# A change to a kernel

A Trainium2 kernel in Tile. Each change is traced through the code before it is run; then its result is given, and at the end why.

## The reference

~~~python
import jax, jax.numpy as jnp
from jax import lax
import numpy as np
D_MODEL = 2048
BATCH = 1
SEQ = 512
DEPTH = 1
CHUNK = 64
PLE_DIM = 256
EPS = 1e-6
ATT_HEAD_DIM = 64
ATT_WIDTH = D_MODEL // 2
ATT_HEADS = ATT_WIDTH // ATT_HEAD_DIM
BAND_CHUNKS = 9
MAX_REL_DIST = 256
GLA_HEADS = 4
GLA_WIDTH = D_MODEL // 2
GLA_DV = GLA_WIDTH // GLA_HEADS
GLA_KEY_WIDTH = GLA_WIDTH // 2
GLA_DK = GLA_KEY_WIDTH // GLA_HEADS
GLA_GATE_RANK = 16
GLA_GATE_TAU = 16.0
MIX_WIDTH = ATT_WIDTH + GLA_WIDTH
IN_SPLITS = (ATT_WIDTH, ATT_WIDTH, ATT_WIDTH,
             GLA_KEY_WIDTH, GLA_KEY_WIDTH,
             GLA_WIDTH, GLA_WIDTH,
             GLA_GATE_RANK)
IN_PROJ_WIDTH = sum(IN_SPLITS)
D_FF = 5632
CONV_WIDTH = 3
kernel_name = "hybrid_chunked_attn_gla_convffn_ple"
def rms_norm(x, w):
    xf = x.astype(jnp.float32)
    y = xf * lax.rsqrt(jnp.mean(xf * xf, axis=-1, keepdims=True) + EPS)
    return (y * w.astype(jnp.float32)).astype(x.dtype)
def split_cols(t, sizes):
    idx = [int(v) for v in np.cumsum(sizes)[:-1]]
    return jnp.split(t, idx, axis=-1)
def rel_pos_bias(table):
    q_idx = jnp.arange(CHUNK) + (BAND_CHUNKS - 1) * CHUNK
    k_idx = jnp.arange(BAND_CHUNKS * CHUNK)
    dist = jnp.clip(q_idx[:, None] - k_idx[None, :], -MAX_REL_DIST, MAX_REL_DIST) + MAX_REL_DIST
    return table[:, dist]
def chunked_band_attention(q, k, v, bias_table):
    B, T, H, hd = q.shape
    nc = T // CHUNK
    pad = (BAND_CHUNKS - 1) * CHUNK
    band = BAND_CHUNKS * CHUNK
    k_pad = jnp.pad(k, ((0, 0), (pad, 0), (0, 0), (0, 0)))
    v_pad = jnp.pad(v, ((0, 0), (pad, 0), (0, 0), (0, 0)))
    bias = rel_pos_bias(bias_table).astype(jnp.float32)[None]
    key_off = jnp.arange(band) - pad
    q_chunks = q.reshape(B, nc, CHUNK, H, hd).transpose(1, 0, 2, 3, 4)
    scale = hd ** -0.5
    neg = jnp.finfo(jnp.float32).min
    def one_chunk(args):
        c, qc = args
        start = c * CHUNK
        kb = lax.dynamic_slice_in_dim(k_pad, start, band, axis=1)
        vb = lax.dynamic_slice_in_dim(v_pad, start, band, axis=1)
        s = jnp.einsum('bqhd,bkhd->bhqk', qc, kb).astype(jnp.float32) * scale + bias
        valid = (start + key_off) >= 0
        s = jnp.where(valid[None, None, None, :], s, neg)
        pr = jax.nn.softmax(s, axis=-1).astype(vb.dtype)
        return jnp.einsum('bhqk,bkhd->bqhd', pr, vb)
    out = lax.map(one_chunk, (jnp.arange(nc), q_chunks))
    return out.transpose(1, 0, 2, 3, 4).reshape(B, T, H * hd)
def gated_linear_attention(q, k, v, log_a):
    B, T, H, dk = q.shape
    dv = v.shape[-1]
    nc = T // CHUNK
    def to_chunks(t):
        return t.reshape(B, nc, CHUNK, H, t.shape[-1]).transpose(0, 1, 3, 2, 4).astype(jnp.float32)
    qc = to_chunks(q) * (dk ** -0.5)
    kc = to_chunks(k)
    vc = to_chunks(v)
    b = jnp.cumsum(to_chunks(log_a), axis=3)
    b_last = b[:, :, :, -1:, :]
    q_dec = qc * jnp.exp(b)
    k_inv = kc * jnp.exp(-b)
    k_to_end = kc * jnp.exp(b_last - b)
    causal = jnp.tril(jnp.ones((CHUNK, CHUNK), dtype=bool))
    attn = jnp.where(causal, jnp.einsum('bnhid,bnhjd->bnhij', q_dec, k_inv), 0.0)
    o_intra = jnp.einsum('bnhij,bnhjv->bnhiv', attn, vc)
    chunk_update = jnp.einsum('bnhjd,bnhjv->bnhdv', k_to_end, vc)
    chunk_decay = jnp.exp(b_last[:, :, :, 0, :])
    def step(S, xs):
        upd, dec = xs
        return dec[..., None] * S + upd, S
    S0 = jnp.zeros((B, H, dk, dv), jnp.float32)
    _, S_prev = lax.scan(step, S0, (chunk_update.transpose(1, 0, 2, 3, 4),
                                    chunk_decay.transpose(1, 0, 2, 3)))
    S_prev = S_prev.transpose(1, 0, 2, 3, 4)
    o_inter = jnp.einsum('bnhid,bnhdv->bnhiv', q_dec, S_prev)
    o = o_intra + o_inter
    return o.transpose(0, 1, 3, 2, 4).reshape(B, T, H, dv)
def causal_depthwise_conv(u, w, bias):
    T = u.shape[1]
    up = jnp.pad(u, ((0, 0), (CONV_WIDTH - 1, 0), (0, 0)))
    y = bias
    for tap in range(CONV_WIDTH):
        y = y + up[:, tap:tap + T] * w[tap]
    return y
def setup_inputs(seed: int = 0) -> dict:
    key = jax.random.key(seed)
    ks = jax.random.split(key, 20)
    f32 = jnp.float32
    def nrm(k, shape, scale):
        return jax.random.normal(k, shape, f32) * scale
    def gain(k, shape):
        return 1.0 + 0.05 * jax.random.normal(k, shape, f32)
    return {
        "x": nrm(ks[0], (BATCH, SEQ, D_MODEL), 1.0),
        "p": nrm(ks[1], (DEPTH, BATCH, SEQ, PLE_DIM), 1.0),
        "norm_mix_w": gain(ks[2], (DEPTH, D_MODEL)),
        "w_in": nrm(ks[3], (DEPTH, D_MODEL, IN_PROJ_WIDTH), D_MODEL ** -0.5),
        "att_rel_bias": nrm(ks[4], (DEPTH, ATT_HEADS, 2 * MAX_REL_DIST + 1), 0.3),
        "w_gla_gate_up": nrm(ks[5], (DEPTH, GLA_GATE_RANK, GLA_KEY_WIDTH), GLA_GATE_RANK ** -0.5),
        "b_gla_gate": nrm(ks[6], (DEPTH, GLA_KEY_WIDTH), 0.5),
        "gla_norm_w": gain(ks[7], (DEPTH, GLA_DV)),
        "w_out": nrm(ks[8], (DEPTH, MIX_WIDTH, D_MODEL), MIX_WIDTH ** -0.5),
        "norm_ffn_w": gain(ks[9], (DEPTH, D_MODEL)),
        "w_ffn_up": nrm(ks[10], (DEPTH, D_MODEL, 2 * D_FF), D_MODEL ** -0.5),
        "w_ffn_conv": nrm(ks[11], (DEPTH, CONV_WIDTH, 2 * D_FF), CONV_WIDTH ** -0.5),
        "b_ffn_conv": nrm(ks[12], (DEPTH, 2 * D_FF), 0.02),
        "w_ffn_down": nrm(ks[13], (DEPTH, D_FF, D_MODEL), D_FF ** -0.5),
        "norm_ple_w": gain(ks[14], (DEPTH, D_MODEL)),
        "w_ple_gate": nrm(ks[15], (DEPTH, D_MODEL, D_MODEL), D_MODEL ** -0.5),
        "w_ple_proj": nrm(ks[16], (DEPTH, PLE_DIM, D_MODEL), PLE_DIM ** -0.5),
        "final_norm_w": gain(ks[17], (D_MODEL,)),
    }
def reference(x, p, norm_mix_w, w_in, att_rel_bias, w_gla_gate_up, b_gla_gate, gla_norm_w,
              w_out, norm_ffn_w, w_ffn_up, w_ffn_conv, b_ffn_conv, w_ffn_down,
              norm_ple_w, w_ple_gate, w_ple_proj, final_norm_w):
    B, T, _ = x.shape
    for i in range(DEPTH):
        h = rms_norm(x, norm_mix_w[i])
        proj = h @ w_in[i]
        q_a, k_a, v_a, q_g, k_g, v_g, r_g, gate_lr = split_cols(proj, IN_SPLITS)
        hs_a = (B, T, ATT_HEADS, ATT_HEAD_DIM)
        y_a = chunked_band_attention(q_a.reshape(hs_a), k_a.reshape(hs_a), v_a.reshape(hs_a),
                                     att_rel_bias[i])
        gate_logit = (gate_lr @ w_gla_gate_up[i] + b_gla_gate[i]).astype(jnp.float32)
        log_a = (jax.nn.log_sigmoid(gate_logit) / GLA_GATE_TAU).reshape(B, T, GLA_HEADS, GLA_DK)
        o_g = gated_linear_attention(q_g.reshape(B, T, GLA_HEADS, GLA_DK),
                                     k_g.reshape(B, T, GLA_HEADS, GLA_DK),
                                     v_g.reshape(B, T, GLA_HEADS, GLA_DV), log_a)
        o_g = rms_norm(o_g.astype(x.dtype), gla_norm_w[i]).reshape(B, T, GLA_WIDTH)
        y_g = o_g * jax.nn.silu(r_g)
        x = x + jnp.concatenate([y_a, y_g], axis=-1) @ w_out[i]
        h = rms_norm(x, norm_ffn_w[i])
        u = causal_depthwise_conv(h @ w_ffn_up[i], w_ffn_conv[i], b_ffn_conv[i])
        u_gate, u_val = jnp.split(u, 2, axis=-1)
        x = x + (jax.nn.gelu(u_gate) * u_val) @ w_ffn_down[i]
        h = rms_norm(x, norm_ple_w[i])
        g = jax.nn.sigmoid(h @ w_ple_gate[i])
        x = x + g * (p[i] @ w_ple_proj[i])
    return rms_norm(x, final_norm_w)
_drawn_inputs = setup_inputs
def setup_inputs(seed=0):
    import zlib
    import numpy as np
    out = dict(_drawn_inputs(seed))
    spreads = {}
    factors = {'gla_norm_w': 2.707, 'b_ffn_conv': 4.21, 'norm_ple_w': 21.289, 'att_rel_bias': 3.219}
    for name, (base, spread) in spreads.items():
        noise = np.random.default_rng([zlib.crc32(name.encode()), seed]).standard_normal(out[name].shape)
        drawn = base * np.exp(spread * noise) if base else spread * noise
        out[name] = __import__('jax').numpy.asarray(drawn.astype(out[name].dtype))
    for name, factor in factors.items():
        out[name] = (out[name] * factor).astype(out[name].dtype)
    return out
~~~

## The kernel

This version passes the check below. Parts that the changes do not touch are left out, as marked.

~~~python
from contextlib import ExitStack
import concourse.bass as bass
import concourse.tile as tile
from concourse import mybir
from concourse.masks import make_identity
from concourse._compat import with_exitstack
F32 = mybir.dt.float32
F32R = mybir.dt.float32r
I32 = mybir.dt.int32
AF = mybir.ActivationFunctionType
ALU = mybir.AluOpType
P = 128
T = 512
D = 2048
# ... lines 15 to 17 left out
TT = T // P
# ... lines 19 to 31 left out
SHIFT = {"v": 32, "pp": 48}
SPLIT = (P, 2096)
# ... lines 34 to 38 left out
def encoder_block(ctx: ExitStack, tc: tile.TileContext, A, out):
# ... lines 40 to 43 left out
    pg = ctx.enter_context(tc.tile_pool(name="pages", bufs=1))
# ... lines 45 to 81 left out
    def page(ring, name, dt=F32, shape=(P, 1024)):
        tags = rings[ring]
        i = counts.get(ring, 0)
        counts[ring] = i + 1
        tag = tags[i % len(tags)]
        return page_pool(tag).tile(list(shape), dt, tag=tag, name=name)
    late = []
    def page_pool(tag):
        return late[0] if tag in LATE else pg
# ... lines 91 to 109 left out
    def split(dst, src):
        nc.scalar.activation(dst[:, 0, :], src, AF.Copy)
        nc.vector.tensor_tensor(dst[:, 1, :], src, dst[:, 0, :].bitcast(F32), ALU.subtract)
# ... lines 113 to 156 left out
    pairs = [pg.tile([P, 2, T], F32, tag=t, name=f"pair_{t}") for t in PAIR_TAGS]
    def filler(pool, n, name, **kw):
        nc.gpsimd.memset(pool.tile([P, n], F32, tag=name, name=name, **kw), 0.0)
    for i in range(3):
        if i:
            filler(pg, 16, f"fill{i}")
        pg.tile(list(SPLIT), F32R, tag=f"w{i}", name="wfirst")
        pg.tile([P, 1024], F32, tag=f"r{i}", name="rfirst")
# ... lines 165 to 169 left out
    def place(kt, half):
        t = first[kt // 4] if half and kt < 8 else front.x["R11" if kt < 8 else "R22" if half else "R21", kt % 8 // 4]
        return t[:, :, kt % 4 * 256:kt % 4 * 256 + 256]
    def load_input(kt):
        if kt == 0:
            nc.sync.dma_start(cols, A["cols"])
        xt = xslot(kt, f"x0_{kt}")
        nc.sync.dma_start(xt, A["x"][kt])
# ... lines 178 to 180 left out
    def vproj(src, c, evict, begins=False, between=None):
        ps = [psum_mm(f"v{c}_{t}") for t in range(TT)]
        for kp in range(KD // 2):
            xs = []
            if begins and kp > 0:
                xs.append(load_input(2 * kp))
            hi, lo = wtile(src[c, kp], f"wv{c}_{kp}", 2 if begins and kp < 2 else 1,
                           (lambda: xs.append(load_input(0))) if begins and kp == 0 else None)
            if begins:
                xs.append(load_input(2 * kp + 1))
# ... lines 191 to 194 left out
            if between is not None:
                between(kp)
            for j in range(2):
# ... lines 198 to 200 left out
                for t in range(TT):
                    x = place(kt, t // 2)
                    sl = slice(t % 2 * P, t % 2 * P + P)
                    nc.tensor.matmul(ps[t], x[:, 0, sl], wh, start=kt == 0, stop=False)
                    nc.tensor.matmul(ps[t], x[:, 0, sl], wl, start=False, stop=False)
                    nc.tensor.matmul(ps[t], x[:, 1, sl], wh, start=False, stop=kt == KD - 1)
        for t in range(TT):
            evict(t, ps[t])
    def first_stats():
        rstd_tok([acc], D, rtok)
# ... lines 211 to 220 left out
    def store_pair(xd, k, a, b, t=None):
        t = (page("x", "tp") if t is None else t).rearrange("p (o t) -> p o t", o=4)
        a0, a1, b0, b1 = a[:, 0:256], a[:, 256:512], b[:, 0:256], b[:, 256:512]
        ops = dict(R11=a0, R21=b0, R22=b1, N1=t[:, 0, :], T3=t[:, 1, :], N2=t[:, 2, :], T4=t[:, 3, :])
        def store(*names):
            for op in names if xd else ():
                store_operand(xd, op, k, ops[op])
        store("R11", "R21", "R22")
        vec.tensor_tensor(ops["N1"], a0, a1, ALU.subtract)
        store("N1")
        vec.tensor_tensor(ops["T3"], b1, a1, ALU.subtract)
        store("T3")
        vec.scalar_tensor_tensor(ops["N2"], ops["N1"], -1.0, b1, ALU.mult, ALU.subtract)
        store("N2")
        vec.scalar_tensor_tensor(ops["T4"], ops["N2"], -1.0, b0, ALU.mult, ALU.subtract)
        store("T4")
        return ops
    X_TAGS = [(op, g) for op in ("R11", "R21", "N2", "N1", "T3", "R22", "T4") for g in range(2)]
    def xtile(op, g, name, dt=F32R):
        pool = xa[0] if X_TAGS.index((op, g)) < 6 else xb[0]
        return pool.tile([P, 2, 1024], dt, tag=f"{op}{g}", name=name)
    mixd = operand_scratch("mix", 8)
# ... lines 243 to 248 left out
    class Stage:
        def __init__(self, name, units, kb, xd, weights, after, sums, edge, last=PLAIN, begin=None, begin_at=0,
                     chained=False, pace=None, late=(), single=False, groups=None):
            self.name, self.kb, self.xd, self.weights, self.after = name, kb, xd, weights, after
            self.begin, self.begin_at, self.pace, self.late = begin, begin_at, pace, late
            self.chained, self.tail, self.quarter = chained, [None, None], None
            self.n = (4, kb - 4 - 2 * chained)
            self.x = {}
            n = len(units)
            self.units = [Unit(self, u, last if i >= n - 2 else PLAIN, edge if i < 2 or i >= n - 2 else sums)
                          for i, u in enumerate(units)]
            for i in range(n):
                self.units[i].pos = i
            if single:
                self.groups = [[self.units[i] for i in g] for g in groups or [(i,) for i in range(n)]]
                return
            self.units[0].first = True
            for i in range(2):
                self.units[i].head = i
                self.units[n - 2 + i].last = i
            self.groups = [self.units[:2]] + [[u] for u in self.units[2:-2]] + [self.units[-2:]]
        def load(self, op, g):
            w = self.n[g] * 256
            t = xtile(op, g, f"{self.name}_{op}{g}")
            self.x[op, g] = t
            nc.sync.dma_start(t[:, 1, :w].bitcast(F32), self.xd[op, g][:, :w])
        def split(self, op, g, body=True, tails=(0, 1)):
            w = self.n[g] * 256
            t = self.x[op, g]
            raw = t[:, 1, :w]
            if body:
                act.activation(t[:, 0, :w], raw.bitcast(F32), AF.Copy)
                vec.tensor_tensor(raw, raw.bitcast(F32), t[:, 0, :w].bitcast(F32), ALU.subtract)
            if self.chained and g == 1:
                for i in tails:
                    c, src = slice(512 + 256 * i, 768 + 256 * i), self.tail[i][op]
                    act.activation(t[:, 0, c], src, AF.Copy)
                    vec.tensor_tensor(t[:, 1, c], src, t[:, 0, c].bitcast(F32), ALU.subtract)
    NEEDS = {"own": ("L11", "L12", "S1", "S3", "L22"), "dma": ("L11", "L12", "S1", "S2*", "S3", "L22"), "dve": ("L11", "L12", "L21", "L22", "S1*", "S2*"),
             "s3": ("L11", "L12", "L21", "L22", "S1*", "S2*")}
    class Unit:
        def __init__(self, stage, u, order, sums):
            self.stage, self.u, self.order, self.sums = stage, u, order, sums
            self.first, self.head, self.last = False, None, None
            self.w, self.tag = {}, {}
            self.kind, self.lead = None, self
            if sums in ("own", "dma"):
                self.uses = dict(L11=2, L12=2, S1=2, S2=2, S3=1, L22=1)
                self.made = {"S2", "S4"}
            else:
                self.uses = dict(L11=3, L12=2, S1=2, S2=2, L21=2, L22=2)
# ... lines 300 to 302 left out
            self.left = dict(A=4, B=1, C=2)
# ... lines 304 to 306 left out
    def retire(tag):
        if tag in free:
            free.remove(tag)
        else:
            retired.append(tag)
    def release(tag):
        if tag in retired:
            retired.remove(tag)
        else:
            free.append(tag)
            issue()
    def raw_page(unit, name):
        unit.tag[name] = free.pop(0)
        t = page_pool(unit.tag[name]).tile([P, 1024], F32, tag=unit.tag[name], name=name.lower())
        unit.w[name] = t
        return t
    def made_page(unit, name):
        wanted.remove((unit, name + "*"))
        return raw_page(unit, name)
    def issue():
        kept, i = 0, 0
        while i < len(wanted):
            unit, name = wanted[i]
            if len(free) <= kept:
                return
            if name[-1] == "*":
                kept += 1
# ... lines 334 to 336 left out
            n = unit.stage.kb * P
            t = raw_page(unit, name)[:, :n]
            src = lambda q: unit.stage.weights(unit.u, q)
            if name[0] == "L":
                nc.sync.dma_start(t, src(name))
            else:
                nc.sync.dma_start(t, src("L21"))
                nc.gpsimd.dma_start(t, src("L22" if name == "S1" else "L11"), accum_op=ALU.add)
    def used(unit, name):
        unit.uses[name] -= 1
        if unit.uses[name] == 0:
            release(unit.tag[name])
    def make(unit, name):
# ... lines 350 to 352 left out
        n = unit.stage.kb * P
        w = lambda q: unit.w[q][:, :n]
        if name == "S1":
            vec.tensor_tensor(made_page(unit, "S1")[:, :n], w("L21"), w("L22"), ALU.add)
            used(unit, "L21")
            used(unit, "L22")
            if unit.sums == "s3":
                unit.made.discard("S3")
                nc.gpsimd.dma_start(w("L21"), w("L11"), accum_op=ALU.add)
                used(unit, "L11")
        elif name == "S2":
            make(unit, "S1")
            if unit.sums == "own":
                unit.w["S2"], unit.tag["S2"] = unit.w["L11"], unit.tag["L11"]
                vec.tensor_tensor(w("L11"), w("L11"), w("S1"), ALU.add)
            else:
                vec.tensor_tensor(made_page(unit, "S2")[:, :n], w("S1"), w("L11"), ALU.add)
                used(unit, "L11")
            used(unit, "S1")
        elif name == "S3":
            make(unit, "S1")
            if "S3" in unit.made or unit.sums == "dve":
                vec.tensor_tensor(w("L21"), w("L21"), w("L11"), ALU.add)
                used(unit, "L11")
# ... lines 377 to 379 left out
    def prep(i, own=None):
        prep_low(prep_high(i, own))
    def prep_high(i, own=None):
        if i >= len(steps):
            return None
        unit, prod = steps[i]
        name = PRODUCTS[prod][0]
        n = unit.stage.kb * P
        make(unit, name)
        if prod == unit.order[0] and unit.sums not in ("own", "dma"):
            make(unit, "S1")
        if i + 1 < len(steps):
            nxt, p = steps[i + 1]
            q = PRODUCTS[p][0]
            if (nxt is unit or nxt.paired) and (q != "S4" or "P6" in nxt.w):
# ... lines 395 to 397 left out
        key = {"S4": "S2"}.get(name, "L21" if name == "S3" and unit.sums not in ("own", "dma") else name)
        raw = unit.w[key]
        if own:
            hi, lo = own
        else:
            both = page("w", "wsplit", F32R, SPLIT)
            at = SHIFT.get(unit.kind, 3)
            hi, lo = both[:, at:at + 1024], both[:, at + 1024:at + 2048]
        act.activation(hi[:, :n], raw[:, :n], AF.Copy)
        unit.w[prod] = hi, lo
# ... lines 408 to 417 left out
    def product(unit, prod, at=None, between=None):
# ... lines 419 to 425 left out
        if unit.kind == "v":
            return value_product(unit, op, unit.banks[b][1], hi, lo, fresh)
        t = unit.banks[b][1][:, 0:256]
        st = unit.stage
        kb = st.kb
        kw = {} if fresh else {"skip_group_check": True}
        for p in range(3):
            for k in range(kb):
                if p * kb + k == at:
                    between()
                x = st.x[op, k // 4][:, p % 2, k % 4 * 256:k % 4 * 256 + 256]
                w = (hi, hi, lo)[p][:, k * P:k * P + P]
                ten.matmul(t, w, x, start=fresh and p == k == 0, stop=p == 2 and k == kb - 1, **kw)
    def value_product(unit, op, t, hi, lo, fresh):
        for j in range(2):
            begin = fresh and j == 0
            kw = {} if begin else {"skip_group_check": True}
            for p in range(3):
                for k in range(4):
                    x = unit.stage.x[op, unit.half][:, p % 2, k * 256 + j * P:k * 256 + j * P + P]
                    w = (hi, hi, lo)[p][:, k * 256:k * 256 + 256]
                    ten.matmul(t[:, j * 256:j * 256 + 256], x, w, start=begin and p == k == 0, stop=p == 2 and k == 3, **kw)
    def value_collect(unit, prod):
# ... lines 449 to 453 left out
        if unit.lead.left[b] == 0:
            banks.append(tag)
        quarter, sign = QUARTERS[prod]
        s, h = int(quarter[1]) - 1, int(quarter[2]) - 1
        if h not in unit.pages:
            unit.pages[h] = page("x" if h else "u", "vo").rearrange("p (j f) -> p j f", j=2)
# ... lines 460 to 469 left out
    def collect(unit, prod):
        if prod == "PP":
            return
        if unit.kind == "v":
# ... lines 474 to 478 left out
        if unit.left[b] == 0:
            banks.append(tag)
        if unit.o is None:
            unit.o = page("u", "u").rearrange("p (s t) -> p s t", s=2)
# ... lines 483 to 491 left out
        if unit.last is not None and unit.stage.quarter and unit.parts[quarter] == 0:
            unit.stage.quarter(unit, quarter)
    x_in = A["x"].rearrange("(s m) p t -> m p s t", s=2)
# ... lines 495 to 498 left out
    def load_x(src, unit):
        unit.xs = page("c", "xs").rearrange("p (s t) -> p s t", s=2)
# ... lines 501 to 504 left out
    def squares(unit, at, c=slice(0, T)):
# ... lines 506 to 514 left out
        return [(at + i, k, lambda f=f, s=s: f(s)) for i, k, f, s in ((0, 2, square, 0), (1, 1, add, 0), (1, 2, square, 1),
# ... lines 516 to 521 left out
    def last_quarter(nxt, col):
        def quarter(unit, name):
# ... lines 524 to 526 left out
            if name == "C11":
                t = page("x", "tp").rearrange("p (o t) -> p o t", o=4)
                nxt().tail[unit.last] = dict(R11=a0, R21=b0, R22=b1, N1=t[:, 0, :], T3=t[:, 1, :], N2=t[:, 2, :], T4=t[:, 3, :])
# ... lines 530 to 534 left out
            def parts():
                if name == "C12":
                    vec.tensor_tensor(t["N1"], a0, a1, ALU.subtract)
                    vec.scalar_tensor_tensor(t["N2"], t["N1"], -1.0, b1, ALU.mult, ALU.subtract)
                    vec.tensor_tensor(t["T3"], b1, a1, ALU.subtract)
                if name == "C21":
                    vec.scalar_tensor_tensor(t["T4"], t["N2"], -1.0, b0, ALU.mult, ALU.subtract)
            agenda[now[0] + 1] += [(1, add), (2, scale)]
            agenda[now[0] + 2].append((1, parts))
        return quarter
    def after_norm(dst, xd, col):
        def after(unit):
            if unit.last is not None:
                return [(1, 0, lambda: nc.sync.dma_start(dst[unit.u], unit.xs))] + squares(unit, 6 + unit.last * 2)
            return [(0, 1, lambda: residual(dst, unit)), (1, 2, lambda: weighted(col, unit)),
                    (2, 1, lambda: store_pair(xd, unit.u, unit.o[:, 0, :], unit.o[:, 1, :]))] + squares(unit, 3)
        return after
    def after_add(dst):
        return lambda unit: [({0: 2, 1: 8}.get(unit.head, 0), 1, lambda: residual(dst, unit))]
    rb2 = rb[:, None, :].broadcast_to([P, 2, T])
    held = {}
    def after_up(unit):
        f = unit.u
        def scale():
            vec.tensor_tensor(unit.o, unit.o, rb2, ALU.mult)
            unit.c = page("c", "cv").rearrange("p (s t) -> p s t", s=2)
# ... lines 561 to 571 left out
        def join():
            ci, k, second = unit.slot
            if second:
                store_pair(gd[ci], k, held[0], unit.c[:, 1, :])
            else:
                held[0] = unit.c[:, 1, :]
        if unit.pos - len(unit.stage.units) in unit.stage.late:
# ... lines 579 to 584 left out
    def load_gate(unit):
        load_x(streams[3], unit)
        unit.pp = page("x", "ppl").rearrange("p (s t) -> p s t", s=2)
        nc.sync.dma_start(unit.pp, ppd[unit.u].rearrange("s p t -> p s t"))
    def after_gate(unit):
        o, xs = unit.o, unit.xs
        return [(0, 1, lambda: vec.tensor_tensor(o, o, rb2, ALU.mult)),
                (0, 2, lambda: act.activation(o, o, AF.Sigmoid)),
                (1, 1, lambda: vec.tensor_tensor(o, o, unit.pp, ALU.mult)),
# ... lines 594 to 596 left out
    stages = [Stage("wo", list(range(8)), 8, mixd, blk2(A["w_out"]), after_norm(streams[1], h2d, nffn), "s3", "dma",
                    begin=lambda u: load_x(streams[0], u), begin_at=6, chained=True)]
    order, f0, slots = [], 0, {}
    for ci, n in enumerate(CHUNKS):
        for k in range(n // 2):
            for second in range(2):
                f = f0 + k + second * n // 2
                order.append(f)
                slots[f] = (ci, k, second)
        f0 += n
    stages.append(Stage("up", order, 8, h2d, lambda f, q: A["w_up"][f + FB * (q[1] == "2"), int(q[2]) - 1], after_up,
                        "own", "own", chained=True, pace=(22, 5.8), late={-3: 2, -2: 6, -1: 12}))
    stages[0].quarter = last_quarter(lambda: stages[4], nffn)
    for u in stages[1].units:
        u.slot = slots[u.u]
    vad, ond = scratch("vad", (8, P, TT, P)), scratch("ond", (4, P, 2, T))
    vgd = scratch("vgd", (4, P, TT, 256))
    ps_ = []
    def product3(po, hi, lo, x, first, last):
        ten.matmul(po, hi, x[:, 0, :], start=first, stop=False)
        ten.matmul(po, hi, x[:, 1, :], start=False, stop=False)
        ten.matmul(po, lo, x[:, 0, :], start=False, stop=last)
    def embedding(unit):
# ... lines 620 to 627 stand in the diff
                product3(pp, hi[:, w], lo[:, w], ps_[0][:, k], k == 0, k == 1)
            act.activation(o[:, i % 2, :], pp, AF.Copy)
# ... lines 630 to 635 stand in the diff
    def attend(unit):
        b, M = unit.u, {}
        o = unit.o
        def tile_(name, cols, dt=F32, tag=None, bufs=1):
            return att[0].tile([P, cols], dt, tag=tag or name, name=name, bufs=bufs)
        def load_e():
            if not bias:
                bias.append(pg.tile([P, 2, T], F32, tag="r7", name="bias"))
            for s in range(2):
                nc.sync.dma_start(bias[0][:, s, :], A["bias"][2 * b + s])
# ... lines 646 to 676 left out
        def soft(h):
            t, at = tile_("sc", 1024, bufs=2), 0
            for s in range(2):
                for i, qt in enumerate(TILES[h]):
                    n = P * (qt + 1)
                    sc = M["sc", s, qt] = t[:, at:at + n]
                    mx = M["mx", s, qt] = tile_("mx", 4, bufs=8)
                    at += n
# ... lines 685 to 710 left out
                    for s in range(2):
                        o = (2 * i + kt) * P
                        ten.matmul(M["y"][s * 64:(s + 1) * 64, qt * P:(qt + 1) * P], M["V"][:, kt, s * 64:(s + 1) * 64],
                                   M["PT"][:, s, o:o + P], start=kt == 0, stop=kt == qt)
        def result():
            if b % 2 == 0:
                ypair[:] = [page("c", "yp").rearrange("p (s t) -> p s t", s=2)]
            act.activation(ypair[0][:, b % 2, :], M["y"], AF.Copy)
        items = [(1, 1, lambda: vec.tensor_tensor(o, o, rb2, ALU.mult)), (3, 0, load_e), (2, 2, high), (3, 1, low), (4, 1, mask), (5, 0, load_v), (11, 1, result)]
        if b % 2:
            items.append((12, 1, lambda: store_pair(mixd, b // 2, ypair[0][:, 0, :], ypair[0][:, 1, :])))
        for h in range(3):
            items += [(t + h, k, lambda f=f, h=h: f(h)) for t, k, f in (
                (5, 6, scores), (6, 1, soft), (7, 1, normal), (7, 5, turn), (8, 1, evict), (8, 4, values))]
        return items
# ... lines 726 to 732 stand in the diff
        def times():
            vec.tensor_tensor(unit.o, unit.o, M["on"], ALU.mult)
        def pair():
            ops = store_pair(mixd if g < 2 else None, 4 + g, unit.o[:, 0, :], unit.o[:, 1, :])
# ... lines 737 to 743 stand in the diff
    def gla_constants():
        gla["minus"] = gt("minus", "minus", TT)
        vec.tensor_scalar(gla["minus"], rtok, -1.0, None, ALU.mult)
        gla["reset"] = reset = gt("reset", "reset")
        nc.gpsimd.memset(reset, 1.0)
        nc.gpsimd.memset(reset.rearrange("p (c j) -> p c j", j=CHUNK)[:, :, 0:1], 0.0)
        gla["causal"] = causal = gla["pool"].tile([P, P], I32, name="causal")
        nc.gpsimd.memset(causal, 1)
        nc.gpsimd.affine_select(causal, causal, pattern=[[1, P]], compare_op=ALU.is_ge, fill=0, base=0, channel_multiplier=-1)
        gla["at"] = gt("attnT", "attnT")
        nc.gpsimd.memset(gla["at"], 0.0)
        gla["up"] = gt("up2", "up2")[0:32]
        nc.sync.dma_start(gla["up"], A["gate_up"])
    by_chunk = lambda x: x.rearrange("p (c j) -> p c j", j=CHUNK)
    each = lambda x: x.rearrange("p (c j) -> p c j", j=1).broadcast_to([P, NCH, CHUNK])
    def gla_head(unit):
        hd, M = unit.u - 16, {}
# ... lines 761 to 776 left out
        def sums():
# ... lines 778 to 798 left out
        def gates_begin():
            i = base[unit]
            for t, k, f in ((0, 0, load_v), (0, 6, logits), (1, 2, softplus), (1, 3, least), (2, 2, logs), (3, 1, sums),
                            (4, 1, powers), (4, 3, falls), (6, 1, decays)):
                agenda[i + t].append((k, f))
# ... lines 804 to 832 left out
        def masked():
            vec.copy_predicated(gla["at"].rearrange("p (t j) -> p t j", j=P),
# ... lines 835 to 847 left out
        def outputs(vb):
            po = M["po", vb] = psum_aux("po")
            for t in range(TT):
                sl = slice(t * P, (t + 1) * P)
                ten.matmul(po[:, sl], M["V"][:, t, vb * P:vb * P + P], gla["at"][:, sl], start=True, stop=t == 0)
                if t > 0:
                    ten.matmul(po[:, sl], M["S"][t][:, vb * P:(vb + 1) * P], M["eb2"][:, sl], start=False, stop=True)
        def evict(vb):
            if vb == 0:
                M["o"] = pg.tile([P, 1024], F32, tag="r7", name="og").rearrange("p (v t) -> p v t", v=2)
# ... lines 858 to 880 left out
        unit.early = gates_begin
# ... lines 882 to 893 left out
    def front_after(unit):
        u = unit.u
        return (attend if u < 8 else after_gates if u < 12 else unit.follow if u < 20 else after_value)(unit)
    def front_weights(u, q):
        s, k = q[1] == "2", int(q[2]) - 1
        if u >= 20:
            return A["w_v_a"][(u - 20) // 2, int(s), k, u % 2]
        if u >= 16:
# ... lines 902 to 910 stand in the diff
            u.kind, u.half, u.c = "v", u.u % 2, (u.u - 20) // 2
            u.pages = {}
# ... lines 913 to 920 stand in the diff
        stages.append(Stage(f"dn{ci}", list(range(8)), n // 2, gd[ci], blk2(A[f"w_dn{ci}"]),
                            after_add(mids[ci + 1]) if ci < 2 else after_norm(streams[3], h3d, nple),
                            "dve", "own", begin=lambda u, s=mids[ci]: load_x(s, u), begin_at=0 if ci else 8, late={}))
    stages.append(Stage("pg", list(range(8)), 8, h3d, blk2(A["w_ple_gate"]), after_gate, "own", "own", last=HALVES,
                        begin=load_gate, begin_at=9, chained=True, pace=(15, 5.3), late={}))
    stages[4].quarter = last_quarter(lambda: stages[8], nple)
# ... lines 927 to 942 stand in the diff
    for a, b in zip(stages[3:], stages[4:]):
        i0 = base[a.units[-1]]
        for n, p in enumerate(PLAIN):
            op = PRODUCTS[p][1]
            for g in range(2):
                start = 2 * n + 2 + g
                if g and b.chained:
                    start = max(start, 5)
# ... lines 951 to 958 stand in the diff
                items = gla_head(u)
# ... lines 960 to 974 stand in the diff
        return raw
    def embedding_split(raw, t):
        ps_[:] = [t.rearrange("p h (k t) -> p k h t", k=2)]
# ... lines 978 to 984 stand in the diff
        late.append(ctx.enter_context(tc.tile_pool(name="late", bufs=1, side="right", reuse_waits="tile")))
        use_rings(BACK_RINGS)
        banks.append("b3")
        free.extend(("r6", "r7", "r8"))
        issue()
        nc.sync.dma_start(cw, A["conv"])
    def more_banks():
# ... lines 992 to 998 stand in the diff
                if st.begin:
                    wait = st.begin_at + 9 * n * (st.name == "dn0") if u.head is not None else 2 * n * (u.last is not None)
                    if st.pace and len(group) == 1:
                        wait = int(st.pace[0] + st.pace[1] * u.pos) - 5 - base[u] + base[st.units[0]]
                    if st.name == "dn0" and u.pos == 2:
                        wait = 5
                    agenda[base[u] + n + wait].append((0, lambda u=u: u.stage.begin(u)))
# ... lines 1006 to 1009 left out
    def reload(i):
        t = xtile(("R11", "R21")[i // 2], i % 2, "x3", F32)
# ... lines 1012 to 1021 left out
    def spare(name):
# ... lines 1023 to 1029 left out
    def add_gated(unit, s, c):
        o, xs = unit.o[:, s, c], unit.xs[:, s, c]
        vec.tensor_tensor(o, o, unit.pp[:, s, c], ALU.mult)
        vec.tensor_tensor(xs, xs, o, ALU.add)
        if unit not in sq_page:
            sq_page[unit] = spare("q").rearrange("p (s t) -> p s t", s=2)
        act.activation(sq_page[unit][:, s, c], xs, AF.Square)
    end = len(steps) - 14
    for n in range(2):
        agenda[end + 2].append((0, lambda n=n: reload(n)))
    agenda[end + 7].append((0, lambda: reload(2)))
    for m in range(4):
        agenda[end + 5 + m].append((2, lambda m=m: weigh(m)))
# ... lines 1043 to 1048 left out
    def rstd_begin(ms):
        n = ms.shape[1]
        w = tp.tile([P, 4 * TT], F32, tag="tok", name="tok", bufs=2)
        vec.tensor_scalar(w[:, 0:n], ms, 1.0 / D, EPS, ALU.mult, ALU.add)
# ... lines 1053 to 1063 left out
    def norm_step(i):
        if i == 11:
            norm["ms"] = mean_square(slice(0, T))
        elif i == 12:
# ... lines 1068 to 1071 left out
        elif i == 13:
            norm["pb"] = psum_aux("pb")
            ten.matmul(norm["pb"], ones, norm["dg"], start=True, stop=True)
        elif i == 14:
# ... lines 1076 to 1079 left out
    xa.append(ctx.enter_context(tc.tile_pool(name="xa", bufs=1, side="right")))
    xb.append(ctx.enter_context(tc.tile_pool(name="xb", bufs=1)))
    for op, g in X_TAGS:
        front.x[op, g] = xtile(op, g, f"in_{op}{g}")
    def operand_sums(k):
        pair = pairs[k]
        for s in range(2):
            nc.scalar.activation(pair[:, s, :], pair[:, s, :], AF.Copy, scale=nmix[:, k + 8 * s:k + 8 * s + 1])
        a0, a1, b0, b1 = (pair[:, i // 2, 256 * (i % 2):256 * (i % 2) + 256] for i in range(4))
# ... lines 1089 to 1093 left out
        for op, src in (("N2", b1), ("N1", a0), ("T3", a1), ("T4", b0)):
            split(front.x[op, k // 4][:, :, k % 4 * 256:k % 4 * 256 + 256], src)
# ... lines 1096 to 1100 left out
    with tc.tile_pool(name="first", bufs=1, side="right") as fp:
        first = [fp.tile([P, 2, 1024], F32R, name=f"first{g}") for g in range(2)]
        for c in range(2):
            def evict(t, ps, c=c):
                v = fp.tile([P, T], F32, tag=f"v{t}", name="vo")
                nc.scalar.activation(v, ps, AF.Copy, scale=rtok[:, t:t + 1])
                nc.sync.dma_start(vgd[2 * c:2 * c + 2, :, t].rearrange("b p v -> p b v"), v.rearrange("p (b v) -> p b v", b=2))
            vproj(A["w_v_g"], c, evict, c == 0, operand_step if c else None)
        gl = page("wr", "wgate_r")
        nc.sync.dma_start(gl[:, :256], A["w_gate"])
        glh = page("w", "glh", F32R, SPLIT)
# ... lines 1112 to 1129 left out
    issue()
    prep(0)
    prep(1)
    pctx.close()
    pp_ = ctx.enter_context(tc.tile_pool(name="banks", bufs=1, space=PSUM, reuse_waits="tile"))
    aux[0] = aux_bank
    actx = ExitStack()
    bias = []
# ... lines 1138 to 1144 stand in the diff
    for e in (vec, act, ten):
        e.on = True
    for i, (unit, prod) in enumerate(steps[:-4]):
        st = unit.stage
        now[0] = i
        todo = sorted(agenda[i], key=lambda x: x[0])
        for k, f in todo:
            if k == 0:
# ... lines 1153 to 1162 left out
        if st.chained and st is not wo:
            norm_step(i - base[st.units[0]])
        if i == len(steps) - 5:
            add_gated(units[-2], both, lo_half)
        if i - len(steps) in EARLY:
            p, op, g = EARLY[i - len(steps)]
            t = xtile(op, g, "last")
            prep(len(steps) + p, (t[:, 0, :], t[:, 1, :]))
        collect(unit, prod)
        if st.chained and st is not wo and unit.head is not None and i == base[unit] + 11:
            norm_root()
        if st is stages[-1] and unit.last is not None:
            if prod == "P4" and unit is units[-2]:
                times_norm(unit, both, lo_half)
        elif prod == unit.order[-1]:
            begin = i + 1
            if st.pace:
                begin = max(begin, base[st.units[0]] + int(st.pace[0] + st.pace[1] * unit.pos))
            if unit.pos - len(st.units) in st.late:
                begin += st.late[unit.pos - len(st.units)]
            for at, k, f in st.after(unit):
                agenda[begin + at].append((k, f))
    def sum_squares(c, parts, ms=None, done=True):
        first = ms is None
# ... lines 1187 to 1191 left out
    def root_begin(ms):
        w = spare("root").rearrange("p (q t) -> p q t", q=4)
        vec.tensor_scalar(w[:, 0], ms, 1.0 / D, EPS, ALU.mult, ALU.add)
# ... lines 1195 to 1208 left out
    u6, u7 = units[-2:]
# ... lines 1210 to 1228 left out
    product(u6, "P3", 15, lambda: ms.update(lo=sum_squares(lo, [acc[:, lo], sq(u7, 0, lo), sq(u7, 1, lo)])))
# ... lines 1230 to 1258 left out
def _blocks(w):
    import numpy as np
    k, m = w.shape
    return np.ascontiguousarray(w.reshape(k // 1024, 8, P, m // P, P).transpose(3, 0, 2, 1, 4).reshape(m // P, k // 1024, P, 1024))
def _vblocks(w):
    import numpy as np
    return np.ascontiguousarray(w.reshape(KD // 2, 2, P, 2, T).transpose(3, 0, 2, 1, 4).reshape(2, KD // 2, P, 1024))
def _layout(x, p, norm_mix_w, w_in, att_rel_bias, w_gla_gate_up, b_gla_gate, gla_norm_w,
            w_out, norm_ffn_w, w_ffn_up, w_ffn_conv, b_ffn_conv, w_ffn_down,
            norm_ple_w, w_ple_gate, w_ple_proj, final_norm_w):
    import numpy as np
    c = np.ascontiguousarray
    cols = lambda v: c(v.reshape(-1, P).T)
    wi = w_in[0]
    a = {
        "x": c(x[0].T).reshape(KD, P, T),
        "p": c(p[0, 0].T).reshape(2, P, T),
        "cols": c(np.concatenate([cols(v) for v in (norm_mix_w[0], norm_ffn_w[0], norm_ple_w[0], final_norm_w,
                                                    b_gla_gate[0], gla_norm_w[0])], axis=1)),
        "gate_up": np.concatenate([w_gla_gate_up[0], w_gla_gate_up[0]], axis=0),
        "w_blk": _blocks(np.concatenate([wi[:, 0:2048], wi[:, 3072:4096], wi[:, 5120:6144]], axis=1)),
        "w_v_a": c(wi[:, 2048:3072].reshape(2, 2, 4, P, 2, 2, 256).transpose(4, 5, 0, 1, 3, 2, 6).reshape(2, 2, 2, 2, P, 1024)),
        "w_v_g": _vblocks(wi[:, 4096:5120]),
        "w_gate": c(wi[:, 6144:6160].reshape(KD, P, 16).transpose(1, 0, 2).reshape(P, KD * 16)),
        "w_out": _blocks(w_out[0].reshape(8, 2, P, D).transpose(1, 0, 2, 3).reshape(D, D)),
        "w_up": _blocks(w_ffn_up[0]),
        "conv": c(np.concatenate([w_ffn_conv[0], b_ffn_conv[0][None]], axis=0).reshape(4, 2 * FB, P).transpose(2, 1, 0)),
        "w_ple_gate": _blocks(w_ple_gate[0]),
        "w_ple_proj": c(w_ple_proj[0].reshape(2, P, 4, 4, P).transpose(2, 1, 3, 0, 4).reshape(4, P, 1024)),
    }
    f0 = 0
    for ci, n in enumerate(CHUNKS):
        wd = w_ffn_down[0][f0 * P:(f0 + n) * P]
        a[f"w_dn{ci}"] = c(wd.reshape(2, n // 2, P, KD, P).transpose(3, 0, 2, 1, 4).reshape(KD, 2, P, n // 2 * P))
        f0 += n
    pos = np.arange(P)[:, None] + (T - P) - np.arange(T)[None, :]
    a["bias"] = c(att_rel_bias[0][:, np.clip(pos, -256, 256) + 256])
    return a
def kernel(**inputs):
# ... lines 1298 to 1300 left out
    arrays = _layout(**{k: np.asarray(v) for k, v in inputs.items()})
    nc = bacc.Bacc("TRN2", target_bir_lowering=False, num_devices=1, dynamic_dma_scratch_size=4096)
    A = {}
    for n, a in arrays.items():
        A[n] = nc.dram_tensor("in_" + n, a.shape, mybir.dt.from_np(a.dtype), kind="ExternalInput").ap()
    out = nc.dram_tensor("out_0", (KD, P, T), F32, kind="ExternalOutput").ap()
    with tile.TileContext(nc) as tc:
        encoder_block(tc, A, out)
    r = run_bass_kernel_spmd(nc, [{"in_" + n: a for n, a in arrays.items()}], core_ids=[0])
    y = r.results[0]["out_0"]
    return np.ascontiguousarray(y.reshape(D, T).T).reshape(1, T, D)
~~~

## The check

Each version is built for the chip and then run in the instruction-level simulator with its race detector on. The run must end, and the outputs must be finite and agree with the reference within bounds. A version can fail by a data race, a semaphore race, a deadlock, NaN or inf, wrong values, a read of memory that it has not written, or a refusal by the build. The simulator fills memory that was never written with NaN and refuses most reads of bytes that still belong to an earlier tile. Tile gives a tile its slot at its first write; tiles of one tag take their slots in the order in which the code first writes them, while other ready work may be reordered; a deadlock over slots is found when the kernel is built. The race detector takes semaphore waits and drains, with what follows from them, as order. Queue order serves between TensorE's matmuls and transposes, except in the row-tile case below; on another engine it does not order a compute instruction's write after an earlier compute instruction's read, whatever the distance. It also counts as data races, when nothing orders them, two engines on one PSUM bank and 32-partition quadrant, reads included; two matmuls from different row tiles of one tiling mode into one bank and quadrant; and two Pool instructions in which different Q7 cores both read or both write the same 16 partitions, the cores being counted from each operand's start partition. A wait on an engine's compute instruction covers its earlier compute instructions. Most reads of SBUF or PSUM bytes last written under another tensor's name are refused, padding included.

## Change 1, to the kernel above

~~~diff
--- before.py
+++ after.py
@@ -620,8 +620,7 @@
         hi, lo = unit.w["PP"]
         for i in range(4):
             if i % 2 == 0:
-                spare = {(0, 2): (pg, "u0"), (1, 2): (late[0], "u3")}.get((unit.u, i))
-                o = (spare[0].tile([P, 1024], F32, tag=spare[1], name="pp_o") if spare else page("c", "pp_o")).rearrange("p (s t) -> p s t", s=2)
+                o = (page("c", "pp_o") if unit.u < 2 else made_page(unit, f"O{i // 2}")).rearrange("p (s t) -> p s t", s=2)
             pp = psum_aux("pp")
             for k in range(2):
                 w = slice((i * 2 + k) * P, (i * 2 + k + 1) * P)
@@ -630,6 +629,8 @@
             if i % 2:
                 m = 4 * unit.u + i - 1
                 nc.scalar.dma_start(ppd[m % 8:m % 8 + 2, m // 8].rearrange("m p t -> p m t"), o)
+                if unit.u >= 2:
+                    release(unit.tag[f"O{i // 2}"])
     TILES = ((3,), (2,), (1, 0))
     att = []
     ypair = []
@@ -726,7 +727,7 @@
     tails = [None, None]
     def load_heads(unit):
         g = unit.u - 8
-        unit.M = {"on": page("x" if g < 2 else "c", "on").rearrange("p (s t) -> p s t", s=2)}
+        unit.M = {"on": page("x" if g < 3 else "c", "on").rearrange("p (s t) -> p s t", s=2)}
         nc.sync.dma_start(unit.M["on"], ond[g])
     def after_gates(unit):
         g, M = unit.u - 8, unit.M
@@ -737,7 +738,9 @@
             if g >= 2:
                 tails[g - 2] = ops
         return [(0, 1, lambda: vec.tensor_tensor(unit.o, unit.o, rb2, ALU.mult)),
-                (0, 2, lambda: act.activation(unit.o, unit.o, AF.Silu)), (1, 1, times), (1, 3, pair)]
+                (0, 2, lambda: act.activation(unit.o, unit.o, AF.Silu))] + (
+                    [(4, 1, times), (5, 1, pair)] if g < 2 else [(1, 1, times), (6, 1, pair)] if g == 2 else
+                    [(0, 3, times), (0, 4, pair)])
     gla = {}
     def gt(name, tag, cols=T):
         return gla["pool"].tile([P, cols], F32, tag=tag, name=name)
@@ -902,9 +905,9 @@
             return A["w_blk"][16 + u - 16 + 4 * s, k]
         j = {"1": u, "2": 8 + u}[q[1]] if u < 8 else 24 + 2 * (u - 8) + (q[1] == "2")
         return A["w_blk"][j, int(q[2]) - 1]
-    linear = Stage("in", [16, 20, 21, 17, 22, 23, 18, 8, 19], 8, None, front_weights, front_after, "own", "own", single=True,
-                   groups=((0,), (1, 2), (3,), (4, 5), (6,), (7,), (8,)))
-    front = Stage("in", [0, 1, 2, 3, 4, 5, 6, 7, 9, 10, 11], 8, None, front_weights, front_after, "dma", "dma", single=True)
+    linear = Stage("in", [16, 20, 21, 17, 22, 23, 18, 8, 19, 9], 8, None, front_weights, front_after, "own", "own", single=True,
+                   groups=((0,), (1, 2), (3,), (4, 5), (6,), (7,), (8,), (9,)))
+    front = Stage("in", [0, 1, 2, 3, 4, 5, 6, 7, 10, 11], 8, None, front_weights, front_after, "dma", "dma", single=True)
     linear.x = front.x
     for u in linear.units:
         if u.u >= 20:
@@ -913,8 +916,9 @@
             if u.half:
                 u.lead = linear.units[u.pos - 1]
                 u.banks = u.lead.banks
-    embed = Stage("pp", [0, 1, 2, 3], 8, None, lambda u, q: A["w_ple_proj"][u], lambda u: [], "dma", "dma", single=True)
-    for u in embed.units:
+    embed, embed_up, embed_pg = (Stage("pp", us, 8, None, lambda u, q: A["w_ple_proj"][u], lambda u: [], "dma", "dma", single=True)
+                                 for us in ([0, 1], [2], [3]))
+    for u in embed.units + embed_up.units + embed_pg.units:
         u.order, u.uses, u.made, u.kind = ("PP",), dict(L11=1), set(), "pp"
     mids = streams[1:3] + [scratch("x2d_", (8, P, 2, T)), streams[3]]
     for ci, n in enumerate(CHUNKS):
@@ -927,16 +931,17 @@
     stages[0].tail = tails
     stages[:0] = [linear, front, embed]
     wo = stages[3]
-    units = [u for st in stages for u in st.units]
+    sequence = stages[:4] + [embed_up] + stages[4:8] + [embed_pg] + stages[8:]
+    units = [u for st in sequence for u in st.units]
     steps = []
     base = {}
-    for st in stages:
+    for st in sequence:
         for group in st.groups:
             base[group[0]] = base[group[-1]] = len(steps)
             steps += [(u, p) for p in group[0].order for u in group]
             for u in group:
                 u.paired = len(group) > 1
-            need = [[(u, name) for name in (NEEDS[u.sums] if u.stage is not embed else ("L11",))] for u in group]
+            need = [[(u, name) for name in (NEEDS[u.sums] if u.kind != "pp" else ("L11",) if u.u < 2 else ("O0*", "O1*", "L11"))] for u in group]
             wanted += [e for es in zip(*need) for e in es]
     agenda = [[] for _ in range(len(steps) + 60)]
     now = [0]
@@ -951,8 +956,15 @@
                 at = 2 * n + (11 if g else 8)
                 if g and b.chained and op in ("R21", "T4"):
                     at = max(at, 14 if op == "R21" else 15)
+                if b.chained and (op, g) == ("T3", 1):
+                    start, at = 16, 19
+                elif b.chained and at > 15:
+                    at += 1
                 agenda[i0 + start].append((0, lambda b=b, op=op, g=g: b.load(op, g)))
                 agenda[i0 + at].append((3, lambda b=b, op=op, g=g: b.split(op, g)))
+        if b.chained:
+            agenda[i0 + 7].append((0, lambda: raws.update(p=embedding_load(page("c", "pT")))))
+            agenda[i0 + 11].append((1, lambda: embedding_split(raws["p"], xtile("T3", 1, "ps"))))
     for st in (linear, front):
         for u in st.units:
             if 16 <= u.u < 20:
@@ -960,15 +972,17 @@
                 u.follow = lambda unit, items=items: items
                 u.early()
             elif 8 <= u.u < 12:
-                agenda[base[u] + (3, 3, 6, 3)[u.u - 8]].append((0, lambda u=u: load_heads(u)))
+                agenda[base[u] + (3, 3, 3, 6)[u.u - 8]].append((0, lambda u=u: load_heads(u)))
     i0 = base[front.units[-1]]
     for n, p in enumerate(PLAIN):
         op = PRODUCTS[p][1]
         for g in range(2):
             kept = (op, g) == ("T3", 1)
-            agenda[i0 + (14 if kept else n + 1)].append((0, lambda op=op, g=g: wo.load(op, g)))
-            agenda[i0 + (16 if kept else n + 4)].append((3, lambda op=op, g=g: wo.split(op, g, True, (0,) if g else ())))
-        at, k = ((9, 1), (9, 1), (10, 1), (12, 1), (16, 3), (14, 3), (15, 3))[n]
+            agenda[i0 + (11 if kept else n + 1)].append((0, lambda op=op, g=g: wo.load(op, g)))
+            agenda[i0 + (13 if kept else n + 5)].append((3, lambda op=op, g=g: wo.split(op, g, True, ())))
+        at = (7, 7, 8, 9, 13, 10, 11)[n]
+        agenda[i0 + at].append((3.5, lambda op=op: wo.split(op, 1, False, (0,))))
+        at, k = ((8, 1), (8, 1), (9, 1), (10, 1), (13, 3.6), (12, 3), (13, 3.6))[n]
         agenda[i0 + at].append((k, lambda op=op: wo.split(op, 1, False, (1,))))
     def embedding_load(raw):
         nc.sync.dma_start(raw.rearrange("p (k t) -> p k t", k=2), A["p"].rearrange("k p t -> p k t"))
@@ -978,7 +992,7 @@
         act.activation(t[:, 0, :], raw, AF.Copy)
         vec.tensor_tensor(t[:, 1, :], raw, t[:, 0, :].bitcast(F32), ALU.subtract)
     raws = {}
-    agenda[i0 + 2].append((0, lambda: raws.update(p=embedding_load(page("c", "pT")))))
+    agenda[i0 + 2].append((0, lambda: raws.update(p=embedding_load(pg.tile([P, 1024], F32, tag="r7", name="pT")))))
     agenda[i0 + 5].append((1, lambda: embedding_split(raws["p"], xtile("T3", 1, "ps"))))
     def attention_done():
         actx.close()
@@ -992,7 +1006,7 @@
         aux_tags[:] = ["b6", "b7"]
         banks.extend(("b4", "b5"))
     agenda[base[front.units[7]] + 7 + 12].append((5, attention_done))
-    agenda[i0 + 11].append((0, more_banks))
+    agenda[i0 + 9].append((0, more_banks))
     for st in stages:
         for group in st.groups:
             for n, u in enumerate(group):
@@ -1138,7 +1152,7 @@
     def open_attention():
         gctx.close()
         att.append(actx.enter_context(tc.tile_pool(name="att", bufs=1, side="right", reuse_waits="tile")))
-    agenda[base[front.units[0]] + 9].append((1.5, open_attention))
+    agenda[base[front.units[0]] + 8].append((1.5, open_attention))
     agenda[base[linear.units[-1]]].append((0, lambda: retire("c0")))
     use_rings(FRONT_RINGS)
     counts["u"] = 1
~~~

### Trace

**Step 1. Inventory, in the diff's order.**
- `embedding`: `pp_o` comes from ring `c` for units 0 and 1, and from `made_page(unit, "O0"/"O1")` for units 2 and 3, which are released after their `ppd` stores.
- `load_heads`: ring `x` for g < 3.
- `after_gates`: new times for `times` and `pair`.
- Unit 9 moves from `front` to the end of `linear`.
- `embed` splits into [0, 1], [2] and [3]; `sequence` puts the last two before `up` and `pg`.
- `need` gains `O0*` and `O1*`.
- Chained loads: `T3` group 1 moves to 16/19, later splits shift by 1, and `pT`/`ps` are added at i0+7 and i0+11.
- `load_heads` offsets change to (3, 3, 3, 6).
- `wo`: load, split and tail times after `i0 = base[front.units[-1]]`.
- `pT` moves to tag `r7`; `more_banks` to i0+9; `open_attention` to +8.

**Step 2. Step numbers.** `self.left = dict(A=4, B=1, C=2)` gives 7 products per unit. `linear` bases: unit 16 at 0, pair 20/21 at 7, 17 at 21, pair 22/23 at 28, 18 at 42, 8 at 49, 19 at 56, 9 at 63. `front` bases: unit 0 at 70, unit 7 at 119, unit 10 at 126, unit 11 at 133. So i0 = 133, embed units run at 140 and 141, and `wo` starts at 142. Before the change, units 9, 10 and 11 all followed unit 7, so i0 was base7+21; now it is base7+14.

**Step 3. Stage indices.** Is `stages[4]` still `up` inside the `wo` lambda, and `stages[8]` still `pg`? `stages` itself is only extended by `stages[:0] = [linear, front, embed]`, giving up = 4 and pg = 8. `sequence` is a separate list: linear, front, embed, wo, embed_up, up, dn0, dn1, dn2, embed_pg, pg (three chunks, from `ci < 2 ... else` and the indices used). The lambdas resolve as before.

**Step 4. `O` pages.** Can `free.pop(0)` find an empty list? `O0*` and `O1*` precede `L11` in `wanted`, and `issue` returns when `len(free) <= kept`. If `L11` was issued, at least two pages remain reserved, since later loads see `kept` of at least 2. `i // 2` gives 0, 0, 1, 1, so each release names the page just stored. The reuse is a Tile-tracked write after the DMA's read. The rest of the body of the `*` branch, after `kept += 1`, is left out.

**Step 5. `T3` group 1 at the chained edges.** The last pair runs `T3` (n = 4) at i0+8 and i0+9. `ps` is written at i0+11, the embedding reads it at i0+14, the next stage loads at i0+16 and splits at i0+19, and the first use is at i0+15+8 = i0+23. The order is sound. How long ring `c` keeps the other pages cannot be counted, because `BACK_RINGS` is left out.

**Step 6. Unit 9 and the heads.** `load_heads(9)` is at 63+3 = 66 and reads `ond[1]`. Head 17 ends at 27, so its items begin at 28, 38 steps earlier. The omitted store offset is not visible, but the distance grew only for the better. `open_attention` is at 78 (k 1.5); unit 0 begins at 77 and its first item other than the multiply on `o`, `high`, is at 79.

**Step 7. `r7` for `pT`.** Unit 7's items begin at 119+7 = 126. `mask` runs at 130 and the last `soft` at 134. `pT` is first written at 135. It is read by the split at 138 with k = 1, and `attention_done` frees `r7` at 138 with k = 5. The printed uses agree; lines 685 to 710, where the bias is read, are left out.

**Step 8. Gate tails.** Unit 10 begins at 133 = i0, and `(6, 1, pair)` puts its tail at i0+6; tail 0 is first split at i0+7. Unit 11 begins at i0+7, and its pair at (0, 4) lands at i0+7; tail 1 is first split at i0+8. Gates 0 and 1 store `mixd` blocks 4 and 5, long before (unit 9's pair is at 75). These hold.

**Step 9. `mixd` group 0.** Who writes blocks 0 to 3 before `wo.load(op, 0)`? In `attend`, odd units append `(12, 1, lambda: store_pair(mixd, b // 2, ...))`. For b = 7 that is block 3. `begin = i + 1` is 126, `front` has no `pace` and its `late` is empty, so the store is traced at 138, which is i0+5. Its input, `result`, is traced at 137.

The load is `agenda[i0 + (11 if kept else n + 1)]` for both groups. `kept` covers only `("T3", 1)`. `Stage.load` reads `self.xd[op, g][:, :w]` with w = 4 * 256 = 1024, so block 3 is in the range.
- n = 0: group 0 of the first operand is loaded at 134.
- n = 1, 2, 3: at 135, 136, 137.
- n = 4 (`T3`, group 0): at 138 with k = 0, before the store's k = 1.
- n = 5, 6: at 139 and 140, after it.

Before the change i0 was base7+21, so the store at base7+19 was i0-2 and the first load at i0+1 came later. Now five operand loads precede the store of block 3.

**Step 10. Could synchronization still give these loads the stored data?** Tile derives dependences from the traced order. A load traced first becomes a read before a write, so the later store waits on it. The split at i0+5 with k = 3 follows the store, but it reads the SBUF tile already loaded and does not reread DRAM. No second load of group 0 is printed. `mixd` is a scratch with no other printed writer of block 3, so those 256 columns have never been written when the DMAs read them.

**Step 11. Remaining places.** `more_banks` at i0+9 coincides with the start of `wo`; the bank lists are partly omitted. `load_gate` for `pg` head units is at least 9 steps after the group's base, behind `embed_pg`. No fault shows there.

**Step 12. Weighing.** The fault in step 9 is fixed by traced order and holds on every schedule. It is met when the first `wo` operand load runs, as a read of never-written scratch. If that DMA read is not itself refused, NaN would follow through the split into `wo`. The forecast is an unwritten read, with NaN as the alternative form.

Verdict before the run: it reads memory that it has not written, or goes out of bounds (chance of passing: 8 in 100).

### Result

The version produced NaN or inf.

~~~text
NonfiniteError: mix_R110_116 has 32768 nan elements, 25%
~~~

## Trying a fix

Step 9 found it. Under `mix_R110_116`, 32768 elements are 128 * 256, one block of four, so 25% fits unstored block 3. A repair must trace group 0 loads after the store at i0+5, with splits following, before `wo` begins at i0+9.

~~~diff
--- before.py
+++ after.py
@@ -979,6 +979,6 @@
         for g in range(2):
             kept = (op, g) == ("T3", 1)
-            agenda[i0 + (11 if kept else n + 1)].append((0, lambda op=op, g=g: wo.load(op, g)))
-            agenda[i0 + (13 if kept else n + 5)].append((3, lambda op=op, g=g: wo.split(op, g, True, ())))
+            agenda[i0 + (11 if kept else n + 1 if g else max(n + 1, 6))].append((0, lambda op=op, g=g: wo.load(op, g)))
+            agenda[i0 + (13 if kept else n + 5 if g else n + 8)].append((3, lambda op=op, g=g: wo.split(op, g, True, ())))
         at = (7, 7, 8, 9, 13, 10, 11)[n]
         agenda[i0 + at].append((3.5, lambda op=op: wo.split(op, 1, False, (0,))))
~~~

Every group 0 load is now traced at i0+6 or i0+7, after the store at i0+5. Its split is at i0+8+n, while the first use is at i0+9+2n, so each operand is ready. Group 1 and the tails keep their times. No page or tile is added. The remaining risk is a hidden fault in the left-out rings or bank lists, which the first failure may have masked. Chance of passing: 72 in 100.

The patched version passed the check.

The run confirms that tracing the group 0 loads after the store of block 3 cures the fault; the patched version was not run on a chip. It gives up the loads from i0+1 to i0+5, bunching six at i0+6 and tracing their splits three steps later. "A repair must" is too strong: block 3 could stay in SBUF as a tail. "before `wo` begins" holds only for the first split. First use at i0+9+2n follows from the printed `steps` and load loops, and rests besides on the product tables and lines of `Unit` that are left out.

## Why change 1 failed

In straight code without a manual dependency, Tile orders a DRAM read only behind stores traced before it. Tile derives its dependences from the traced order, so in straight code without a manual dependency a load traced first does not wait for a later store of its bytes. Before the change, unit 9 stood among the units after unit 7 and kept `i0` two steps past that store. A chip would read stale DRAM and compute wrong values (not run).

The trace in hindsight. Steps 9 and 10 decided it: cause, block and order are right. Step 12 ranked a refused unwritten read first and NaN second; the run reported NaN, so that ranking was wrong. Step 3 is false in "`stages` itself is only extended by `stages[:0] = [linear, front, embed]`": `stages.append` also adds `up`, the `dn` stages and `pg`; the indices 4 and 8 still hold. Step 6 is false in "the distance grew only for the better": unit 9's base was 119 before the change, so `load_heads(9)` moved from 122 to 66 and its distance from head 17's items at 28 shrank from 94 steps to 38. Steps 5 and 9 take `T3` as n = 4 from order lists left out, inferred from the tag and timing tuples; steps 4, 5, 7 and 11 also touch left-out lines. The pass of the patched version shows that ring `c`, `r7` and the bank lists hold under this check, though their left-out lines remain unread.

To carry over. When a change moves a unit's base or an agenda offset, recompute for each DRAM scratch block the step of its store, and the key `k` within that step, against those of its first load.
